# Start-up phase of the hybrid block: load order and modelled load latency, PE warm-up, broadcast of the norm gain, splitting of the v weights, interleaving of the first h blocks with the v projection, and ordering of the Strassen-type operand preparation

A Trainium2 kernel in Tile, reviewed for correctness before it was run.

## The reference

~~~python
import jax, jax.numpy as jnp
from jax import lax
import numpy as np
D_MODEL = 1024
BATCH = 1
SEQ = 1024
DEPTH = 1
CHUNK = 64
N_HEADS_SB = 8
HEAD_DIM_SB = 64
D_SB = N_HEADS_SB * HEAD_DIM_SB
N_GROUPS_SGU = 8
GROUP_DIM_SGU = 64
D_SGU = N_GROUPS_SGU * GROUP_DIM_SGU
SGU_CHUNK = 128
Q_BLOCK = 128
EPS = 1e-6
IN_WIDTHS = (D_SB, D_SB, D_SB, D_SB, D_SGU, D_SGU, D_SGU, D_MODEL, D_MODEL)
D_IN = 4 * D_SB + 3 * D_SGU + 2 * D_MODEL
kernel_name = 'stickbreak_sgu_gated_hybrid'
def rmsnorm(x, g):
    xf = x.astype(jnp.float32)
    y = xf * lax.rsqrt(jnp.mean(xf * xf, axis=-1, keepdims=True) + EPS)
    return (y * g.astype(jnp.float32)).astype(x.dtype)
def split_points():
    pts, acc = [], 0
    for w in IN_WIDTHS[:-1]:
        acc += w
        pts.append(acc)
    return pts
def stick_breaking_attention(q, k, v):
    b, s, h, dh = q.shape
    scale = dh ** -0.5
    qf = q.astype(jnp.float32).transpose(0, 2, 1, 3) * scale
    kf = k.astype(jnp.float32).transpose(0, 2, 1, 3)
    vf = v.astype(jnp.float32).transpose(0, 2, 1, 3)
    outs = []
    for start in range(0, s, Q_BLOCK):
        end = start + Q_BLOCK
        qb = qf[:, :, start:end]
        kb = kf[:, :, :end]
        vb = vf[:, :, :end]
        z = jnp.einsum('bhqd,bhkd->bhqk', qb, kb)
        t_idx = start + jnp.arange(Q_BLOCK)[:, None]
        s_idx = jnp.arange(end)[None, :]
        before = s_idx < t_idx
        log_keep = jnp.where(before, jax.nn.log_sigmoid(-z), 0.0)
        log_stick = lax.cumsum(log_keep, axis=3, reverse=True) - log_keep
        log_w = jax.nn.log_sigmoid(z) + log_stick
        w = jnp.where(before, jnp.exp(log_w), 0.0)
        outs.append(jnp.einsum('bhqk,bhkd->bhqd', w, vb))
    o = jnp.concatenate(outs, axis=2)
    return o.transpose(0, 2, 1, 3).astype(q.dtype)
def spatial_gating(u, v, ln_g, ln_b, w_s, b_s):
    b, s, g, c = v.shape
    vf = v.astype(jnp.float32)
    mu = jnp.mean(vf, axis=-1, keepdims=True)
    var = jnp.mean(jnp.square(vf - mu), axis=-1, keepdims=True)
    vn = (vf - mu) * lax.rsqrt(var + EPS) * ln_g.astype(jnp.float32) + ln_b.astype(jnp.float32)
    vn = vn.reshape(b, s // SGU_CHUNK, SGU_CHUNK, g, c)
    pos = jnp.arange(SGU_CHUNK)
    mask = (pos[None, :] // CHUNK) <= (pos[:, None] // CHUNK)
    w = jnp.where(mask[None], w_s.astype(jnp.float32), 0.0)
    mixed = jnp.einsum('gts,bnsgc->bntgc', w, vn) + b_s.astype(jnp.float32).T[None, None, :, :, None]
    return u * mixed.reshape(b, s, g, c).astype(u.dtype)
def setup_inputs(seed: int = 0) -> dict:
    key = jax.random.key(seed)
    ks = jax.random.split(key, 13)
    f32 = jnp.float32
    x = jax.random.normal(ks[0], (BATCH, SEQ, D_MODEL), f32)
    norm_g = 1.0 + 0.1 * jax.random.normal(ks[1], (DEPTH, D_MODEL), f32)
    w_in = jax.random.normal(ks[2], (DEPTH, D_MODEL, D_IN), f32) * D_MODEL ** -0.5
    sgu_ln_g = 1.0 + 0.1 * jax.random.normal(ks[3], (DEPTH, N_GROUPS_SGU, GROUP_DIM_SGU), f32)
    sgu_ln_b = 0.1 * jax.random.normal(ks[4], (DEPTH, N_GROUPS_SGU, GROUP_DIM_SGU), f32)
    w_spatial = jax.random.normal(ks[5], (DEPTH, N_GROUPS_SGU, SGU_CHUNK, SGU_CHUNK), f32) * SGU_CHUNK ** -0.5
    b_spatial = 1.0 + 0.1 * jax.random.normal(ks[6], (DEPTH, N_GROUPS_SGU, SGU_CHUNK), f32)
    w_up_a = jax.random.normal(ks[7], (DEPTH, D_SB, D_MODEL), f32) * D_SB ** -0.5
    w_up_b = jax.random.normal(ks[8], (DEPTH, D_SGU, D_MODEL), f32) * D_SGU ** -0.5
    w_out = jax.random.normal(ks[9], (DEPTH, D_MODEL, D_MODEL), f32) * D_MODEL ** -0.5
    final_norm_g = 1.0 + 0.1 * jax.random.normal(ks[10], (D_MODEL,), f32)
    return {'x': x, 'norm_g': norm_g, 'w_in': w_in, 'sgu_ln_g': sgu_ln_g, 'sgu_ln_b': sgu_ln_b,
            'w_spatial': w_spatial, 'b_spatial': b_spatial, 'w_up_a': w_up_a, 'w_up_b': w_up_b,
            'w_out': w_out, 'final_norm_g': final_norm_g}
def reference(x, norm_g, w_in, sgu_ln_g, sgu_ln_b, w_spatial, b_spatial, w_up_a, w_up_b, w_out, final_norm_g):
    b, s, _ = x.shape
    pts = split_points()
    for l in range(DEPTH):
        h = rmsnorm(x, norm_g[l])
        proj = jnp.einsum('bsd,de->bse', h, w_in[l])
        q, k, v, z_a, u_b, v_b, z_b, g_a, g_b = jnp.split(proj, pts, axis=-1)
        y_a = stick_breaking_attention(
            q.reshape(b, s, N_HEADS_SB, HEAD_DIM_SB),
            k.reshape(b, s, N_HEADS_SB, HEAD_DIM_SB),
            v.reshape(b, s, N_HEADS_SB, HEAD_DIM_SB)).reshape(b, s, D_SB) * jax.nn.silu(z_a)
        y_b = spatial_gating(
            jax.nn.gelu(u_b).reshape(b, s, N_GROUPS_SGU, GROUP_DIM_SGU),
            jax.nn.gelu(v_b).reshape(b, s, N_GROUPS_SGU, GROUP_DIM_SGU),
            sgu_ln_g[l], sgu_ln_b[l], w_spatial[l], b_spatial[l]).reshape(b, s, D_SGU) * jax.nn.silu(z_b)
        p_a = jnp.einsum('bse,ed->bsd', y_a, w_up_a[l])
        p_b = jnp.einsum('bse,ed->bsd', y_b, w_up_b[l])
        merged = jax.nn.sigmoid(g_a) * p_a + jax.nn.sigmoid(g_b) * p_b
        x = x + jnp.einsum('bsd,de->bse', merged, w_out[l])
    return rmsnorm(x, final_norm_g)
_drawn_inputs = setup_inputs
def setup_inputs(seed=0):
    import zlib
    import numpy as np
    out = dict(_drawn_inputs(seed))
    spreads = {}
    factors = {'sgu_ln_g': 3.47, 'sgu_ln_b': 3.425, 'b_spatial': 2.735}
    for name, (base, spread) in spreads.items():
        noise = np.random.default_rng([zlib.crc32(name.encode()), seed]).standard_normal(out[name].shape)
        drawn = base * np.exp(spread * noise) if base else spread * noise
        out[name] = __import__('jax').numpy.asarray(drawn.astype(out[name].dtype))
    for name, factor in factors.items():
        out[name] = (out[name] * factor).astype(out[name].dtype)
    return out
~~~

## The kernel before

This version passed the check below.

~~~python
import heapq
import math
from contextlib import ExitStack
import concourse.bass as bass
import concourse.tile as tile
from concourse import mybir
from concourse.masks import make_identity
from concourse._compat import with_exitstack
F32 = mybir.dt.float32
F32R = mybir.dt.float32r
AF = mybir.ActivationFunctionType
ALU = mybir.AluOpType
AX = mybir.AxisListType
P = 128
S = 1024
D = 1024
KT = 8
EPS = 1e-6
GELU_C = 0.044715
GELU_S = 1.5957691216057308
LAT = 0.5
SCAN = 2.0
class Buf:
    def __init__(self, plan, tag, shape, dt):
        self.plan, self.tag, self.shape, self.dt = plan, tag, tuple(shape), dt
        self.order = None
        self.psum = tag in plan.psum_tags
        self.touched = []
        self.left = 0
        self.held = tag not in plan.slots
        self.tile = None
    def __getitem__(self, idx):
        return View(self, idx if isinstance(idx, tuple) else (idx,))
    @property
    def all(self):
        return View(self, ())
    def ap(self):
        if self.tile is None:
            self.tile = self.plan.make_tile(self)
        return self.tile
class View:
    def __init__(self, buf, idx, post=None):
        self.buf, self.idx, self.post = buf, idx, post
        box = []
        for d, size in enumerate(buf.shape):
            i = idx[d] if d < len(idx) else slice(None)
            if isinstance(i, int):
                box.append((i, i + 1))
            else:
                box.append(i.indices(size)[:2])
        self.box = ((0, 1),) if buf.psum else tuple(box)
        self.n = math.prod(b - a for a, b in box[1:])
    def map(self, fn):
        prev = self.post
        v = View(self.buf, self.idx, (lambda a: fn(prev(a))) if prev else fn)
        return v
    def f32(self):
        return self.map(lambda a: a.bitcast(F32))
    def ap(self):
        a = self.buf.ap()
        if self.idx:
            a = a[self.idx]
        return self.post(a) if self.post else a
def raw_words(v):
    return v.ap().bitcast(F32) if v.buf.dt == F32R else v.ap()
class Task:
    __slots__ = ("eng", "cost", "fn", "bufs", "deps", "users", "idx", "prio", "tail", "waiting", "ready", "end",
                 "shared")
class Plan:
    def __init__(self, tc, make_tile, slots, psum_tags):
        self.tc, self.nc, self.make_tile = tc, tc.nc, make_tile
        self.slots, self.psum_tags = dict(slots), psum_tags
        self.tag_count = {}
        self.tasks = []
        self.offset = 0
    def buf(self, tag, shape=(P, 512), dt=F32):
        return Buf(self, tag, shape, dt)
    def add(self, eng, cost, fn, out, ins, tail=0.0):
        t = Task()
        t.eng, t.cost, t.fn, t.tail = eng, cost, fn, tail
        t.idx = len(self.tasks)
        t.prio = t.idx + (self.offset if eng != "PE" else 0)
        t.shared = eng in ("DVE", "POOL") and len([v for v in ins if v.n > 64 and not v.buf.psum]) > 1
        t.deps, t.users, t.bufs = set(), [], []
        for v, write in [(v, True) for v in out] + [(v, False) for v in ins]:
            b = v.buf
            for box, w, other in b.touched:
                if (w or write) and other is not t and all(a < d and c < e for (a, e), (c, d) in zip(box, v.box)):
                    t.deps.add(other)
            b.touched.append((v.box, write, t))
            if b.order is None:
                b.order = self.tag_count.get(b.tag, 0)
                self.tag_count[b.tag] = b.order + 1
            if b not in t.bufs:
                t.bufs.append(b)
                b.left += 1
        for o in t.deps:
            o.users.append(t)
        self.tasks.append(t)
    def mm(self, out, lhsT, rhs, start, stop, **kw):
        self.add("PE", max(0.109, rhs.n * 0.000417 + 0.0135) * (2 if rhs.buf.dt == F32 else 1),
                 lambda: self.nc.tensor.matmul(out.ap(), lhsT=lhsT.ap(), rhs=rhs.ap(), start=start, stop=stop, **kw),
                 [out], [lhsT, rhs])
    def transpose(self, out, in_, ident):
        self.add("PE", 0.109, lambda: self.nc.tensor.transpose(out=out.ap(), in_=in_.ap(), identity=ident.ap()),
                 [out], [in_, ident])
    def act(self, out, in_, func, scale=1.0, accum=None):
        cost = in_.n * 0.000833 + (0.165 if in_.buf.psum else 0.2) + (0.19 if accum is not None else 0)
        ins, outs = [in_], [out] + ([accum] if accum is not None else [])
        if isinstance(scale, View):
            ins.append(scale)
            cost += 0.093
        def fn():
            kw = {"accum_out": accum.ap()} if accum is not None else {}
            sc = scale.ap() if isinstance(scale, View) else scale
            return self.nc.scalar.activation(out=out.ap(), in_=in_.ap(), func=func, scale=sc, **kw)
        self.add("ACT", cost, fn, outs, ins)
    def act_add(self, out, in_, col, scale=1.0):
        self.add("ACT", in_.n * 0.000833 + 0.25,
                 lambda: self.nc.scalar.activation(out=out.ap(), in_=in_.ap(), func=AF.Identity, bias=col.ap(),
                                                   scale=scale),
                 [out], [in_, col])
    def copy(self, out, in_):
        self.add("ACT", in_.n * 0.000833 + (0.165 if in_.buf.psum else 0.2),
                 lambda: self.nc.scalar.copy(out=out.ap(), in_=in_.ap()), [out], [in_])
    def copy2x(self, out, in_):
        self.add("DVE", in_.n * (0.001042 if in_.buf.psum else 0.00052) + 0.15,
                 lambda: self.nc.vector.tensor_copy(out.ap(), in_.ap()), [out], [in_])
    def tt(self, out, in0, in1, op, eng="DVE"):
        e = self.nc.vector if eng == "DVE" else self.nc.gpsimd
        cost = out.n * 0.001042 + 0.14 if eng == "DVE" else out.n * 0.0024 + 0.06
        self.add(eng, cost, lambda: e.tensor_tensor(out=out.ap(), in0=in0.ap(), in1=in1.ap(), op=op),
                 [out], [in0, in1])
    def stt(self, out, in0, scalar, in1, op0, op1):
        ins = [in0, in1] + ([scalar] if isinstance(scalar, View) else [])
        self.add("DVE", out.n * 0.001042 + 0.2,
                 lambda: self.nc.vector.scalar_tensor_tensor(
                     out=out.ap(), in0=in0.ap(), scalar=scalar.ap() if isinstance(scalar, View) else scalar,
                     in1=in1.ap(), op0=op0, op1=op1), [out], ins)
    def ts(self, out, in0, s1, s2, op0, op1=None, eng="DVE"):
        e = self.nc.vector if eng == "DVE" else self.nc.gpsimd
        cost = out.n * 0.00052 + 0.15 if eng == "DVE" else 0.2
        kw = {"op1": op1} if op1 is not None else {}
        self.add(eng, cost, lambda: e.tensor_scalar(out=out.ap(), in0=in0.ap(), scalar1=s1, scalar2=s2, op0=op0,
                                                    **kw), [out], [in0])
    def reduce(self, out, in_):
        self.add("DVE", in_.n * 0.001042 + 0.15,
                 lambda: self.nc.vector.tensor_reduce(out=out.ap(), in_=in_.ap(), axis=AX.X, op=ALU.add),
                 [out], [in_])
    def scan_mult(self, out, in_, init=None):
        self.add("DVE", in_.n * 0.0021 + 0.15,
                 lambda: self.nc.vector.tensor_tensor_scan(out.ap(), in_.ap(), in_.ap(),
                                                           1.0 if init is None else init.ap(), op0=ALU.mult,
                                                           op1=ALU.bypass),
                 [out], [in_] + ([] if init is None else [init]))
    def scan(self, out, in_, floor, init):
        self.add("DVE", in_.n * 0.0021 + 0.15,
                 lambda: self.nc.vector.tensor_tensor_scan(out.ap(), in_.ap(), floor.ap(), init, op0=ALU.mult,
                                                           op1=ALU.max), [out], [in_, floor])
    def move(self, out, in_):
        self.add("POOL", 0.15, lambda: self.nc.gpsimd.tensor_copy(out.ap(), in_.ap()), [out], [in_])
    def causal(self, v, fill):
        self.add("POOL", 0.6,
                 lambda: self.nc.gpsimd.affine_select(out=v.ap(), in_=v.ap(), pattern=[[-1, P]],
                                                      compare_op=ALU.is_gt, fill=fill, base=0,
                                                      channel_multiplier=1), [v], [v])
    def rsqrt(self, out, in_, nhalf):
        self.tt(out, in_, nhalf, ALU.pow, eng="POOL")
        self.tasks[-1].cost = 0.3 + 0.165 * out.n
    def hi_lo(self, hi, lo, src, eng="DVE"):
        self.copy(hi, src)
        self.tt(lo, src, hi.f32(), ALU.subtract, eng=eng)
    def load(self, out, dram, queue=None):
        q = queue or self.nc.sync
        rows = out.box[0][1] - out.box[0][0]
        view = isinstance(dram, View)
        self.add("DMA", out.n * rows * 4 / 360e3 + 0.02,
                 lambda: q.dma_start(out=raw_words(out), in_=dram.ap() if view else dram), [out], [dram] if view else [],
                 tail=5.0)
    def store(self, dram, in_, queue=None):
        q = queue or self.nc.sync
        view = isinstance(dram, View)
        self.add("DMA", in_.n * P * 4 / 360e3 + 0.02,
                 lambda: q.dma_start(out=dram.ap() if view else dram, in_=raw_words(in_)), [dram] if view else [], [in_],
                 tail=5.0)
    def issue(self):
        now, seq, port = 0.0, 0, 0.0
        events = []
        ready = {}
        busy = {}
        turn = {}
        free = dict(self.slots)
        order = []
        for t in self.tasks:
            t.waiting, t.ready = len(t.deps), 0.0
            busy.setdefault(t.eng, 0.0)
            ready.setdefault(t.eng, [])
            if not t.deps:
                heapq.heappush(ready[t.eng], (t.prio, t.idx, t))
        def can_start(t):
            need = {}
            for b in t.bufs:
                if not b.held:
                    need.setdefault(b.tag, []).append(b.order)
            for tag, orders in need.items():
                nxt = turn.get(tag, 0)
                if free[tag] < len(orders) or sorted(orders) != list(range(nxt, nxt + len(orders))):
                    return False
            return True
        done = 0
        while done < len(self.tasks):
            started = False
            for eng, heap in ready.items():
                if busy[eng] > now + 1e-9:
                    continue
                skipped = []
                pick = None
                while heap:
                    item = heapq.heappop(heap)
                    if can_start(item[2]):
                        pick = item[2]
                        break
                    skipped.append(item)
                for item in skipped:
                    heapq.heappush(heap, item)
                if pick is None:
                    continue
                for b in pick.bufs:
                    if not b.held:
                        b.held = True
                        free[b.tag] -= 1
                        turn[b.tag] = turn.get(b.tag, 0) + 1
                order.append(pick)
                pick.end = now + pick.cost
                if pick.shared:
                    pick.end = port = max(now, port) + pick.cost
                busy[eng] = pick.end
                seq += 1
                heapq.heappush(events, (pick.end, seq, 0, pick))
                done += 1
                started = True
            if started:
                continue
            if not events:
                stuck = [(t.idx, t.eng, [(b.tag, b.order, b.held, turn.get(b.tag, 0), free[b.tag]) for b in t.bufs])
                         for h in ready.values() for _, _, t in sorted(h)[:4]]
                raise RuntimeError(f"no operation can start: {stuck[:12]}")
            now = events[0][0]
            while events and events[0][0] <= now + 1e-9:
                _, _, kind, t = heapq.heappop(events)
                if kind == 1:
                    heapq.heappush(ready[t.eng], (t.prio, t.idx, t))
                elif kind == 2:
                    free[t] += 1
                elif kind == 0:
                    for u in t.users:
                        lag = t.tail if t.eng == "DMA" else 0.0 if u.eng == t.eng else LAT
                        u.ready = max(u.ready, now + lag)
                        u.waiting -= 1
                        if u.waiting == 0:
                            seq += 1
                            heapq.heappush(events, (max(u.ready, now), seq, 1, u))
                    for b in t.bufs:
                        b.left -= 1
                        if b.left == 0 and b.tag in free:
                            seq += 1
                            heapq.heappush(events, (now + t.tail + LAT, seq, 2, b.tag))
        self.length = max(t.end for t in self.tasks)
        for t in order:
            ins = t.fn()
            if t.eng != "DMA":
                self.tc.keep_in_program_order(ins)
PAIRS = ([(4 + p, p) for p in range(4)] + [(12, 13), (14, 15)] + [(28 + 2 * e, 29 + 2 * e) for e in range(8)]
         + [(16, 17), (24, 25), (18, 19), (26, 27), (20, 21), (22, 23)])
KQ, ZA, GATE, U, ZB, VB = 0, 4, 6, (14, 16), (15, 17), (18, 19)
@with_exitstack
def hybrid_block(
    ctx: ExitStack,
    tc: tile.TileContext,
    x: bass.AP,
    norm_g: bass.AP,
    w_pairs: bass.AP,
    w_v: bass.AP,
    sgu_ln_g: bass.AP,
    sgu_ln_b: bass.AP,
    w_spatial: bass.AP,
    b_spatial: bass.AP,
    w_up: bass.AP,
    w_out: bass.AP,
    final_norm_g: bass.AP,
    out: bass.AP,
):
    nc = tc.nc
    const = ctx.enter_context(tc.tile_pool(name="const", bufs=1))
    sb = ctx.enter_context(tc.tile_pool(name="sb", bufs=1))
    dram = ctx.enter_context(tc.tile_pool(name="dram", bufs=1, space=bass.MemoryType.DRAM))
    ps = ctx.enter_context(tc.tile_pool(name="ps", bufs=1, space=bass.MemoryType.PSUM))
    slots = {"T": 14, "k": 6, "r": 5, "ak": 4, "e": 4, "f1": 4, "f2": 6, "a": 7, "b": 8, "os": 2, "s": 16,
             "X": 1, "Y": 1, "Z": 1, "z": 2, "tr": 2, "o": 1}
    psum_tags = {"X", "Y", "Z", "z", "tr", "o"}
    uid = [0]
    def make_tile(b):
        uid[0] += 1
        name = f"{b.tag}{uid[0]}"
        if b.tag == "d":
            return dram.tile(list(b.shape), b.dt, name=name)
        if b.tag == "c":
            return const.tile(list(b.shape), b.dt, name=name)
        pool = ps if b.psum else sb
        return pool.tile(list(b.shape), b.dt, tag=b.tag, name=name, bufs=slots[b.tag])
    pl = Plan(tc, make_tile, slots, psum_tags)
    buf = pl.buf
    def cbuf(shape):
        return buf("c", shape)
    ident = cbuf((P, P))
    make_identity(nc, ident.ap())
    ident = ident.all
    nhalf = cbuf((P, 16))
    nc.vector.memset(nhalf.ap(), -0.5)
    one = cbuf((P, 16))
    nc.vector.memset(one.ap(), 1.0)
    sums = cbuf((P, 16))
    gcol = cbuf((P, 16))
    shift = cbuf((P, 4, P))
    carry = cbuf((P, 64))
    def small(c=1):
        return buf("s", (P, 16))[:, 0:c]
    def blocks(v, k):
        return v.map(lambda a: a.rearrange("p (k c) -> p k c", k=k))
    def half_of(half):
        return slice(half * 512, half * 512 + 512)
    def rms_scale(ss_in, cols):
        ms = small(cols)
        pl.ts(ms, ss_in, EPS, None, ALU.add, eng="POOL")
        r = small(cols)
        pl.rsqrt(r, ms, nhalf[:, 0:cols])
        return r
    QUAD = (P, 4, 512)
    xb = [buf("k", (P, D)) for _ in range(8)]
    gb = buf("T", (P, D))
    wv_raw = [None] * 8
    for i in range(8):
        if i < 6:
            pl.load(xb[i].all, x[i * P:(i + 1) * P, :])
        if i == 0:
            pl.load(gb.all, norm_g.broadcast_to([P, D]))
        if i < 4:
            for kt in (2 * i, 2 * i + 1):
                if kt < 7:
                    wv_raw[kt] = buf("a")
                    pl.load(wv_raw[kt].all, w_v[kt])
    def pair_of(tag="T"):
        return [buf(tag, QUAD, F32R), buf(tag, QUAD, F32R)]
    b11_raw, b21_raw = buf("T", QUAD), buf("T", QUAD)
    hq = {(0, 0): pair_of(), (1, 0): pair_of()}
    wv_hi = [buf("T", QUAD, F32R) for _ in range(2)]
    wv_lo = [buf("f1", dt=F32R) for _ in range(3)] + [buf("f2", dt=F32R) for _ in range(5)]
    b12_raw, t1_raw, t2_raw = buf("T", QUAD), buf("T", QUAD), buf("T", QUAD)
    hq[1, 1] = pair_of()
    b12 = [[buf("r", dt=F32R) for _ in range(4)], [buf("e", dt=F32R) for _ in range(4)]]
    def make_h(i):
        half, cs = i // 4, slice((i % 4) * P, (i % 4) * P + P)
        xt = xb[i]
        if i >= 6:
            pl.load(xt.all, x[i * P:(i + 1) * P, :])
        junk = buf("ak", (P, D), mybir.dt.bfloat16)
        ss = small()
        pl.act(junk.all, xt.all, AF.Square, scale=1.0 / 32, accum=ss)
        r = rms_scale(ss, 1)
        for kq in range(2):
            fs = slice(kq * 512, kq * 512 + 512)
            pl.stt(xt[:, fs], xt[:, fs], r, gb[:, fs], ALU.mult, ALU.mult)
            tr = buf("tr")
            for k in range(4):
                kt = kq * 4 + k
                pl.transpose(tr[:, k * P:(k + 1) * P], xt[:, kt * P:(kt + 1) * P], ident)
            src = blocks(tr.all, 4)
            if half == 0:
                pl.hi_lo(hq[kq, 0][0][:, :, cs], hq[kq, 0][1][:, :, cs], src)
                pl.copy((b11_raw, b21_raw)[kq][:, :, cs], src)
            elif kq == 0:
                pl.copy(b12_raw[:, :, cs], src)
                for k in range(4):
                    ks = slice(k * P, (k + 1) * P)
                    pl.copy(b12[0][k][:, cs], tr[:, ks])
                    pl.tt(b12[1][k][:, cs], tr[:, ks], b12[0][k][:, cs].f32(), ALU.subtract)
                pl.tt(t1_raw[:, :, cs], src, b11_raw[:, :, cs], ALU.subtract)
            else:
                pl.hi_lo(hq[1, 1][0][:, :, cs], hq[1, 1][1][:, :, cs], src)
                pl.tt(t2_raw[:, :, cs], src, t1_raw[:, :, cs], ALU.subtract)
                pl.tt(b12_raw[:, :, cs], src, b12_raw[:, :, cs], ALU.subtract)
    def h_block(i, kt):
        half, cs, kq = i // 4, slice((i % 4) * P, (i % 4) * P + P), kt // 4
        if (kq, half) == (0, 1):
            return b12[0][kt % 4][:, cs], b12[1][kt % 4][:, cs]
        q = hq[kq, half]
        return q[0][:, kt % 4, cs], q[1][:, kt % 4, cs]
    v_all = buf("d", (8, P, 8, P))
    vacc = [0]
    def v_unit(i):
        acc = buf(("X", "Y", "Z", "o")[i % 4])
        n = 0
        for kt in range(KT):
            hh, hl = h_block(i, kt)
            whi, wlo = wv_hi[kt // 4][:, kt % 4, :], wv_lo[kt].all
            for a, b in ((hh, whi), (hl, whi), (hh, wlo)):
                pl.mm(acc.all, a, b, n == 0, n == 23)
                n += 1
        for a in range(2):
            st = buf("b", (P, 4, P), F32R)
            src = blocks(acc[:, a * 256:a * 256 + 256], 4)
            pl.hi_lo(st[:, :, 0:64], st[:, :, 64:128], src)
            pl.store(v_all[i, :, 4 * a:4 * a + 4, :], st.all)
    for i in range(4):
        make_h(i)
        for kt in (2 * i, 2 * i + 1):
            if kt == 7:
                wv_raw[kt] = buf("a")
                pl.load(wv_raw[kt].all, w_v[kt])
            pl.hi_lo(wv_hi[kt // 4][:, kt % 4, :], wv_lo[kt].all, wv_raw[kt].all)
    for i in range(4):
        v_unit(i)
    for i in range(4, 8):
        make_h(i)
    for i in range(4, 8):
        v_unit(i)
    def split_quad(raws):
        hi, lo = pair_of()
        for c in range(2):
            if len(raws) == 1:
                cs = slice(2 * c, 2 * c + 2)
                pl.hi_lo(hi[:, cs, :], lo[:, cs, :], raws[0][:, cs, :])
            else:
                cs = slice(2 * c, 2 * c + 2)
                pl.hi_lo(hi[:, cs, :], lo[:, cs, :], raws[c].all)
        return hi, lo
    t4_raw = [buf("k", (P, 2, 512)) for _ in range(2)]
    for c in range(2):
        cs = slice(2 * c, 2 * c + 2)
        pl.tt(t4_raw[c].all, b21_raw[:, cs, :], t2_raw[:, cs, :], ALU.subtract)
    T = {1: hq[0, 0], 2: hq[1, 0], 3: hq[1, 1]}
    T[5] = split_quad([t1_raw])
    T[6] = split_quad([t2_raw])
    T[7] = split_quad([b12_raw])
    T[4] = split_quad(t4_raw)
    groups = [0]
    def project(g, use, keep=True):
        use_at, pl.offset = pl.offset, -9000
        def after(j, half, v, in_psum):
            pl.offset = use_at
            use(j, half, v, in_psum)
            pl.offset = -9000
        raw = {}
        for q in ((0, 0), (1, 0), (1, 1), (0, 1)):
            raw[q] = buf("a", (P, 4, P))
            pl.load(raw[q].all, w_pairs[g, 2 * q[0] + q[1]].rearrange("p (k e) -> p k e", e=P))
        def parts(v, eng="DVE"):
            hi, lo = buf("b", (P, 4, P), F32R), buf("b", (P, 4, P), F32R)
            pl.hi_lo(hi.all, lo.all, v.all, eng)
            return hi, lo
        def product(i, w, acc, start, stop=True):
            n = 0
            for kt in range(4):
                for a, b in ((w[0], T[i][0]), (w[0], T[i][1]), (w[1], T[i][0])):
                    pl.mm(acc.all, a[:, kt, :], b[:, kt, :], start and n == 0, stop and n == 11,
                          skip_group_check=True)
                    n += 1
        groups[0] += 1
        y, z, xx = buf("XY"[groups[0] % 2]), buf("Z"), buf("YX"[groups[0] % 2])
        s1 = s2 = s4 = buf("a", (P, 4, P))
        w1 = parts(raw[0, 0])
        pl.tt(s1.all, raw[1, 0].all, raw[1, 1].all, ALU.add, eng="POOL")
        w5 = parts(s1)
        product(1, w1, y, True)
        pl.copy(xx.all, y.all)
        pl.tt(s2.all, s1.all, raw[0, 0].all, ALU.subtract)
        product(5, w5, z, True)
        p5 = buf("f2")
        pl.copy(p5.all, z.all)
        w6 = parts(s2)
        product(6, w6, y, False)
        u2 = buf("f2")
        pl.copy(u2.all, y.all)
        w2 = parts(raw[0, 1], "POOL")
        s3 = raw[1, 0]
        pl.tt(s3.all, raw[0, 0].all, raw[1, 0].all, ALU.subtract, eng="POOL")
        product(2, w2, xx, False)
        after(0, 0, xx.all, True)
        w7 = parts(s3)
        product(7, w7, y, False)
        pl.tt(p5.all, y.all, p5.all, ALU.add)
        after(1, 1, p5.all, False)
        pl.tt(s4.all, raw[0, 1].all, s2.all, ALU.subtract)
        w3 = parts(s4)
        product(3, w3, z, False)
        pl.tt(u2.all, z.all, u2.all, ALU.add)
        after(0, 1, u2.all, False)
        w4 = parts(raw[1, 1], "POOL")
        product(4, w4, y, False)
        if keep:
            c21 = buf("f2")
            pl.copy(c21.all, y.all)
            after(1, 0, c21.all, False)
        else:
            after(1, 0, y.all, True)
        pl.offset = use_at
    kq_hi = [buf("d", (2, P, S)) for _ in range(4)]
    kq_lo = [buf("d", (2, P, S)) for _ in range(4)]
    def near(in_psum):
        return "DVE" if in_psum else "POOL"
    def make_kq(p):
        def use(j, half, v, in_psum):
            hi, lo = buf("f2", dt=F32R), buf("f2", dt=F32R)
            pl.hi_lo(hi.all, lo.all, v, near(in_psum))
            pl.store(kq_hi[p][j, :, half_of(half)], hi.all)
            pl.store(kq_lo[p][j, :, half_of(half)], lo.all)
        project(KQ + p, use)
    za = [buf("d", (P, S)) for _ in range(4)]
    def make_za(a):
        def use(j, half, v, in_psum):
            t = buf("f2")
            pl.act(t.all, v, AF.Sigmoid)
            pl.tt(t.all, v, t.all, ALU.mult, eng=near(in_psum))
            pl.store(za[2 * a + j][:, half_of(half)], t.all)
        project(ZA + a, use)
    gates = [buf("d", (P, S)) for _ in range(16)]
    def make_gates(a):
        def use(j, half, v, in_psum):
            t = buf("f2").all if in_psum else v
            pl.act(t, v, AF.Sigmoid)
            pl.store(gates[2 * a + j][:, half_of(half)], t)
        project(GATE + a, use, False)
    y_a = [buf("d", (P, S)) for _ in range(4)]
    def load_head(p, h):
        hs = slice(64 * h, 64 * h + 64)
        kh, kl, q, v = (buf("k", (P, S), F32R), buf("k", (P, S), F32R), buf("k", (P, S), F32R),
                        buf("k", (P, 8, P), F32R))
        for side in range(2):
            pl.load(kh[64 * side:64 * side + 64, :], kq_hi[p][0, hs, :])
        pl.load(q[0:64, :], kq_hi[p][1, hs, :])
        pl.load(q[64:128, :], kq_lo[p][1, hs, :])
        for side in range(2):
            pl.load(kl[64 * side:64 * side + 64, :], kq_lo[p][0, hs, :])
        pl.load(v.all, v_all[:, :, 2 * p + h, :].map(lambda a: a.rearrange("b p c -> p b c")))
        return kh, kl, q, v
    first_one = cbuf((P, 512))
    nc.vector.memset(first_one.ap(), 0.0)
    nc.vector.tensor_copy(first_one.ap()[:, 384:512], ident.ap())
    def attn_row(kh, kl, q, i, c, cr):
        diag = i // 4 == c
        w = (i % 4 + 1) * P if diag else 512
        z = buf("z")[:, 0:w]
        qs, ks = q[:, i * P:(i + 1) * P], slice(512 * c, 512 * c + w)
        pl.mm(z, qs, kh[:, ks], True, False)
        pl.mm(z, qs, kl[:, ks], False, True)
        keep, beta = buf("ak", (P, 544)), buf("r")
        pl.act(keep[:, 0:w], z, AF.Sigmoid, scale=-0.125)
        pl.act(beta[:, 0:w], z, AF.Sigmoid, scale=0.125)
        edge = keep[:, w:w + 1]
        kr = keep[:, 0:w].map(lambda a: a[:, ::-1])
        if diag:
            pl.add("POOL", 0.15, lambda: nc.gpsimd.memset(edge.ap(), 0.0), [edge], [])
            pl.scan(kr, kr, first_one[:, 512 - w:512].map(lambda a: a[:, ::-1]), 0.0)
            if c == 1:
                pl.copy(cr, keep[:, 0:1])
        else:
            pl.copy(edge, cr)
            pl.scan_mult(kr, kr, cr)
        pl.tt(beta[:, 0:w], beta[:, 0:w], keep[:, 1:w + 1], ALU.mult, eng="DVE" if diag else "POOL")
        return beta
    def attn_step(kh, kl, q, v, p, h, ch, os_):
        o = buf("o")
        first = True
        for c in range(ch, -1, -1):
            crs = [carry[:, 8 * (2 * p + h) + ii:8 * (2 * p + h) + ii + 1] for ii in range(4)]
            w = [attn_row(kh, kl, q, 4 * ch + ii, c, crs[ii]) for ii in range(4)]
            for j in range(4):
                i0 = j if c == ch else 0
                off = i0 * P
                tr = buf("tr")
                for ii in range(i0, 4):
                    pl.transpose(tr[:, ii * P:(ii + 1) * P], w[ii][:, j * P:(j + 1) * P], ident)
                wh, wl = buf("e", dt=F32R), buf("e", dt=F32R)
                pl.hi_lo(wh[:, off:512], wl[:, off:512], tr[:, off:512])
                va = v[:, 4 * c + j, :]
                pl.mm(o[:, off:512], va, wh[:, off:512], first, False)
                pl.mm(o[:, off:512], va, wl[:, off:512], False, c == 0 and j == 3)
                first = False
        mine, other = slice(64 * h, 64 * h + 64), slice(64 - 64 * h, 128 - 64 * h)
        pl.copy(os_[mine, :], o[other, :])
        pl.tt(os_[mine, :], o[mine, :], os_[mine, :], ALU.add)
        if h == 1:
            g = buf("f1")
            pl.load(g.all, za[p][:, half_of(ch)])
            pl.tt(os_.all, os_.all, g.all, ALU.mult, eng="POOL")
            if p < 3:
                pl.store(y_a[p][:, half_of(ch)], os_.all)
    pl.load(gcol[:, 0:4], sgu_ln_g)
    def mix_weights(e):
        raw = buf("a", (P, 2, P))
        pl.load(raw.all, w_spatial[:, 2 * e:2 * e + 2, :])
        cut = raw[64:128, :, 0:64]
        pl.add("DVE", 0.25, lambda: nc.vector.memset(cut.ap(), 0.0), [cut], [])
        w = buf("b", (P, 4, P), F32R)
        pl.hi_lo(w[:, 0:2, :], w[:, 2:4, :], raw.all)
        return w
    def gelu_gate(v, tag="f1"):
        t = buf(tag)
        pl.act(t.all, v, AF.Square)
        pl.act_add(t.all, t.all, one[:, 0:1], GELU_C)
        pl.tt(t.all, t.all, v, ALU.mult)
        pl.act(t.all, t.all, AF.Sigmoid, scale=GELU_S)
        return t
    uz = [buf("d", (P, S)) for _ in range(4)]
    u = [buf("d", (P, S)) for _ in range(4)]
    y_b = [buf("d", (P, S)) for _ in range(4)]
    def make_u(a):
        def use(j, half, v, in_psum):
            t = gelu_gate(v)
            pl.tt(t.all, t.all, v, ALU.mult, eng=near(in_psum))
            pl.store(u[2 * a + j][:, half_of(half)], t.all)
        project(U[a], use)
    def make_zb(a):
        def use(j, half, v, in_psum):
            t = buf("f1")
            pl.act(t.all, v, AF.Sigmoid)
            pl.tt(t.all, t.all, v, ALU.mult, eng=near(in_psum))
            us = buf("f1")
            pl.load(us.all, u[2 * a + j][:, half_of(half)])
            pl.tt(us.all, us.all, t.all, ALU.mult, eng="POOL")
            pl.store(uz[2 * a + j][:, half_of(half)], us.all)
        project(ZB[a], use)
    def wide(v):
        return v.map(lambda a: a.unsqueeze(2).broadcast_to([P, 8, 64]))
    def make_shift(e, ws):
        lnb = buf("f1", (P, 4, P))
        pl.load(lnb[:, 0, :], sgu_ln_b.rearrange("o g c -> o (g c)")[:, e * P:(e + 1) * P].broadcast_to([P, P]))
        for gl in range(2):
            pl.load(lnb[64 * gl:64 * gl + 64, 1, :], b_spatial[2 * e + gl].unsqueeze(0).broadcast_to([64, P]))
        hl = buf("e", (P, 4, P), F32R)
        hi, lo = hl[:, 0, :], hl[:, 1, :]
        pl.hi_lo(hi, lo, lnb[:, 0, :])
        acc = buf("o")
        for n, (w, b) in enumerate(((0, hi), (0, lo), (1, hi))):
            pl.mm(acc[:, 0:256], b, ws[:, 2 * w:2 * w + 2, :], n == 0, n == 2)
        for gl in range(2):
            rows = slice(64 * gl, 64 * gl + 64)
            pl.tt(shift[rows, e, :], acc[rows, gl * P:gl * P + P], lnb[rows, 1, :], ALU.add)
    def make_vb(a):
        ws = {}
        def use(j, half, v, in_psum):
            e = 2 * a + j
            if j not in ws:
                ws[j] = mix_weights(e)
                make_shift(e, ws[j])
            t = gelu_gate(v, "r")
            pl.tt(t.all, t.all, v, ALU.mult, eng=near(in_psum))
            tr = buf("tr")
            for n in range(4):
                pl.transpose(tr[:, n * P:(n + 1) * P], t[:, n * P:(n + 1) * P], ident)
            t3 = blocks(t.all, 8)
            mu = small(8)
            pl.reduce(mu, blocks(tr.all, 8))
            pl.stt(t3, wide(mu), -1.0 / 64, blocks(tr.all, 8), ALU.mult, ALU.add)
            sq = buf("f1")
            pl.act(sq.all, t.all, AF.Square, scale=0.125)
            vs = small(8)
            pl.reduce(vs, blocks(sq.all, 8))
            r = rms_scale(vs, 8)
            pl.tt(t3, t3, wide(r), ALU.mult)
            hi, lo = buf("e", (P, 4, P), F32R), buf("e", (P, 4, P), F32R)
            pl.hi_lo(hi.all, lo.all, blocks(t.all, 4))
            mx = buf("ak", (P, 4, P))
            acc = buf("o")
            for gl in range(2):
                g = 2 * e + gl
                cs = slice(gl * 64, gl * 64 + 64)
                av = acc[:, gl * 256:gl * 256 + 256].map(lambda a: a.rearrange("p (n c) -> p n c", c=64))
                for n, (w, b) in enumerate(((0, hi), (0, lo), (1, hi))):
                    pl.mm(av, ws[j][:, 2 * w + gl, :], b[:, :, cs], gl == 0 and n == 0, gl == 1 and n == 2, skip_group_check=True)
            pl.copy(mx.all.map(lambda a: a.rearrange("p n (g c) -> p g n c", c=64)),
                    acc.all.map(lambda a: a.rearrange("p (g n c) -> p g n c", g=2, c=64)))
            tm = buf("z")
            for n in range(4):
                pl.transpose(tm[:, n * P:(n + 1) * P], mx[:, n, :], ident)
            m4 = mx.all
            pl.stt(m4, blocks(tm.all, 4), gcol[:, e:e + 1],
                   shift[:, e, :].map(lambda a: a.unsqueeze(1).broadcast_to([P, 4, P])), ALU.mult, ALU.add)
            us = buf("f1")
            pl.load(us.all, uz[e][:, half_of(half)])
            pl.tt(us.all, us.all, mx.all.map(lambda a: a.rearrange("p n c -> p (n c)")), ALU.mult, eng="POOL")
            pl.store(y_b[e][:, half_of(half)], us.all)
        project(VB[a], use)
    def ahead(fn, *args):
        pl.offset = -6000
        fn(*args)
        pl.offset = 0
    sums_of = {}
    def head(p, h):
        parts = load_head(p, h)
        for ch in range(2):
            if h == 0:
                sums_of[p, ch] = buf("os")
            attn_step(*parts, p, h, ch, sums_of[p, ch])
    ORDER = ("u0 kq0 zb0 vb0 +za0 +u1 zb1 vb1 h0 +g2 kq1 h1 h2 g4 h3 +kq3 "
             "+g0 +kq2 h4 +za1 g5 g6 g3 h5 h6 h7 g1 +g7")
    groups_of = {"kq": make_kq, "u": make_u, "zb": make_zb, "vb": make_vb, "za": make_za, "g": make_gates}
    for word in ORDER.split():
        name = word.strip("+0123456789")
        n = int(word[-1])
        if name == "h":
            head(n // 2, n % 2)
        else:
            (ahead if word[0] == "+" else lambda fn, k: fn(k))(groups_of[name], n)
    ys = {}
    def load_y(br, half):
        yh, yl = pair_of()
        for p in range(4):
            if br == 0 and p == 3:
                raw = sums_of[p, half]
            else:
                raw = buf("a")
                pl.load(raw.all, (y_a, y_b)[br][p][:, half_of(half)])
            pl.hi_lo(yh[:, p, :], yl[:, p, :], raw.all)
        ys[br, half] = (yh, yl)
    accs = [0]
    def acc_buf(tags):
        accs[0] += 1
        return buf(tags[accs[0] % len(tags)])
    def up_weights(br, e, hi, lo):
        raw = buf("a", (P, 4, P))
        pl.load(raw.all, w_up[e, br].rearrange("p (k e) -> p k e", e=P))
        pl.hi_lo(hi, lo, raw.all)
        return hi, lo
    def up(br, e, half, w, tags, use):
        t = buf("f2")
        pl.load(t.all, gates[8 * br + e][:, half_of(half)])
        acc = acc_buf(tags)
        n = 0
        for kt in range(4):
            for a, b in ((0, 0), (0, 1), (1, 0)):
                pl.mm(acc.all, sub(w[a], slice(kt * P, (kt + 1) * P)), ys[br, half][b][:, kt, :], n == 0, n == 11)
                n += 1
        pl.tt(t.all, acc.all, t.all, ALU.mult)
        use(e, half, t)
    def sub(v, fs):
        return View(v.buf, v.idx[:-1] + (fs,)) if len(v.idx) > 1 else v.buf[:, fs]
    merged_b = [buf("d", (P, S)) for _ in range(8)]
    def up_b():
        for half in range(2):
            load_y(1, half)
        for e in range(8):
            w = up_weights(1, e, buf("b", (P, 512), F32R).all, buf("b", (P, 512), F32R).all)
            for half in range(2):
                up(1, e, half, w, "XYZ", lambda e, half, t: pl.store(merged_b[e][:, half_of(half)], t.all))
    ahead(up_b)
    m_hi, m_lo = [], []
    for e in range(8):
        if e < 6:
            mt = buf("T", (P, 2, S), F32R)
            m_hi.append(mt[:, 0, :])
            m_lo.append(mt[:, 1, :])
        else:
            m_hi.append(buf("k", (P, S), F32R).all)
            m_lo.append(buf("k", (P, S), F32R).all)
    wo = [[], []]
    wo_tags = ["r"] * 4 + ["e"] * 4 + ["ak"] * 2 + ["f1"] * 2
    def wo_parts(kt, c):
        raw = buf("a")
        pl.load(raw.all, w_out[kt, :, c * 512:c * 512 + 512])
        if c == 0:
            if kt < 6:
                hi, lo = [buf(tag, dt=F32R).all for tag in wo_tags[2 * kt:2 * kt + 2]]
            else:
                t = buf("k", (P, 2, 512), F32R)
                hi, lo = t[:, 0, :], t[:, 1, :]
        else:
            hi, lo = wo1[kt // 4][0][:, kt % 4, :], wo1[kt // 4][1][:, kt % 4, :]
        pl.hi_lo(hi, lo, raw.all)
        wo[c].append((hi, lo))
    wa = [buf("T", QUAD, F32R) for _ in range(4)]
    wa = [up_weights(0, e, wa[e // 2][:, 2 * (e % 2), :], wa[e // 2][:, 2 * (e % 2) + 1, :]) for e in range(8)]
    def merge(e, half, t):
        fs = half_of(half)
        t1 = buf("f2")
        pl.load(t1.all, merged_b[e][:, fs])
        pl.tt(t.all, t.all, t1.all, ALU.add)
        pl.hi_lo(sub(m_hi[e], fs), sub(m_lo[e], fs), t.all)
    def up_a(half, tags):
        load_y(0, half)
        for e in range(8):
            up(0, e, half, wa[e], tags, merge)
    TAGS = ("X", "Y", "Z", "z", "z", "o")
    ahead(up_a, 0, "XYZ")
    up_a(1, TAGS)
    for e in range(8):
        wo_parts(e, 0)
    wo1 = [pair_of(), pair_of()]
    for kt in range(KT):
        wo_parts(kt, 1)
    fg = [buf("b"), buf("b")]
    for c in range(2):
        pl.load(fg[c].all, final_norm_g[c * 512:c * 512 + 512].unsqueeze(0).broadcast_to([P, 512]))
    res = {}
    for c in range(2):
        for a in range(2):
            t = buf("T", (P, 4, 512))
            for i in range(4):
                res[c, 4 * a + i] = t[:, i, :]
            for n in range(2):
                r0 = (4 * a + 2 * n) * P
                pl.load(t[:, 2 * n:2 * n + 2, :],
                        x[r0:r0 + 256, c * 512:c * 512 + 512].rearrange("(b p) d -> p b d", p=P))
    def out_unit(i, c, n0, n1, ss):
        acc = acc_buf(TAGS)[:, 0:n1 - n0]
        n = 0
        for kt in range(KT):
            whi, wlo = wo[c][kt]
            for a, b in ((m_hi, whi), (m_hi, wlo), (m_lo, whi)):
                pl.mm(acc, sub(a[kt], slice(i * P, (i + 1) * P)), sub(b, slice(n0, n1)) if len(b.idx) else
                      b.buf[:, n0:n1], n == 0, n == 23)
                n += 1
        rs = sub(res[c, i], slice(n0, n1))
        pl.tt(rs, acc, rs, ALU.add)
        junk = buf("f2")
        pl.act(junk[:, 0:n1 - n0], rs, AF.Square, scale=1.0 / 32, accum=ss)
    for i in range(8):
        si = sums[:, i:i + 1]
        out_unit(i, 0, 0, 512, si)
        pl.ts(si, si, EPS, None, ALU.add, eng="POOL")
        rs = res[0, i]
        pl.tt(rs, rs, fg[0].all, ALU.mult, eng="POOL")
    for i in range(8):
        si = sums[:, i:i + 1]
        orow = out[i * P:(i + 1) * P, :]
        cuts = (0, 512) if i < 7 else (0, 256, 512)
        for n0, n1 in zip(cuts, cuts[1:]):
            ss = small()
            out_unit(i, 1, n0, n1, ss)
            pl.tt(si, si, ss, ALU.add)
        r = small()
        pl.rsqrt(r, si, nhalf[:, 0:1])
        r0, r1 = res[0, i], res[1, i]
        pl.act(r0, r0, AF.Copy, scale=r)
        pl.store(orow[:, 0:512], r0, nc.scalar)
        pl.stt(r1, r1, r, fg[1].all, ALU.mult, ALU.mult)
        pl.store(orow[:, 512:1024], r1)
    pl.issue()
def kernel(**inputs):
    import numpy as _np
    import concourse.bacc as _bacc
    from concourse.bass_utils import run_bass_kernel_spmd as _run
    nc = _bacc.Bacc("TRN2", target_bir_lowering=False, num_devices=1, dynamic_dma_scratch_size=1024)
    given = {n: _np.asarray(a) for n, a in inputs.items()}
    w_in = given["w_in"].reshape(8, P, 44, P)
    pairs = _np.stack([_np.stack([w_in[4 * kh:4 * kh + 4, :, t].transpose(1, 0, 2).reshape(P, 512)
                                  for t in ts for kh in range(2)]) for ts in PAIRS])
    laid = {
        "x": given["x"].reshape(1024, 1024),
        "norm_g": given["norm_g"],
        "w_pairs": pairs,
        "w_v": given["w_in"].reshape(8, P, 5632)[:, :, 1024:1536],
        "sgu_ln_g": given["sgu_ln_g"][0].reshape(4, P).T,
        "sgu_ln_b": given["sgu_ln_b"],
        "w_spatial": given["w_spatial"][0].transpose(2, 0, 1),
        "b_spatial": given["b_spatial"][0],
        "w_up": _np.stack([given[n][0].reshape(4, P, 8, P).transpose(2, 1, 0, 3).reshape(8, P, 512)
                           for n in ("w_up_a", "w_up_b")], axis=1),
        "w_out": given["w_out"].reshape(8, P, 1024),
        "final_norm_g": given["final_norm_g"],
    }
    arrays, args = {}, {}
    for name, a in laid.items():
        a = _np.ascontiguousarray(a)
        arrays[f"in_{name}_dram"] = a
        args[name] = nc.dram_tensor(f"in_{name}_dram", a.shape, mybir.dt.from_np(a.dtype),
                                    kind="ExternalInput").ap()
    o = nc.dram_tensor("out_0_dram", (1024, 1024), F32, kind="ExternalOutput").ap()
    with tile.TileContext(nc) as tc:
        hybrid_block(tc, out=o, **args)
    r = _run(nc, [arrays], core_ids=[0])
    return r.results[0]["out_0_dram"].reshape(1, 1024, 1024)
~~~

## The change

The change shortens the opening of the kernel. It keeps TensorE busy with throwaway matmuls and transposes while the first loads arrive, and it loads a single row of `norm_g` and broadcasts it into PSUM with a one-row matmul against ones instead of a 128-row DMA. The v weights are split on VectorE and GpSimd instead of ScalarE, their loads are re-paced under a shorter modelled latency, and `make_h(4)` runs before `v_unit(3)`. The last v stores are staged in `ak`, and the `t4_raw` work gets its own early priority.

~~~diff
--- before.py
+++ after.py
@@ -169,15 +169,15 @@
         self.tasks[-1].cost = 0.3 + 0.165 * out.n
     def hi_lo(self, hi, lo, src, eng="DVE"):
         self.copy(hi, src)
         self.tt(lo, src, hi.f32(), ALU.subtract, eng=eng)
-    def load(self, out, dram, queue=None):
+    def load(self, out, dram, queue=None, tail=5.0):
         q = queue or self.nc.sync
         rows = out.box[0][1] - out.box[0][0]
         view = isinstance(dram, View)
         self.add("DMA", out.n * rows * 4 / 360e3 + 0.02,
                  lambda: q.dma_start(out=raw_words(out), in_=dram.ap() if view else dram), [out], [dram] if view else [],
-                 tail=5.0)
+                 tail=tail)
     def store(self, dram, in_, queue=None):
         q = queue or self.nc.sync
         view = isinstance(dram, View)
         self.add("DMA", in_.n * P * 4 / 360e3 + 0.02,
@@ -311,8 +311,10 @@
     pl = Plan(tc, make_tile, slots, psum_tags)
     buf = pl.buf
     def cbuf(shape):
         return buf("c", shape)
+    shift = cbuf((P, 4, P))
+    nc.vector.memset(shift.ap()[:, 0, :], 1.0)
     ident = cbuf((P, P))
     make_identity(nc, ident.ap())
     ident = ident.all
     nhalf = cbuf((P, 16))
@@ -320,9 +322,8 @@
     one = cbuf((P, 16))
     nc.vector.memset(one.ap(), 1.0)
     sums = cbuf((P, 16))
     gcol = cbuf((P, 16))
-    shift = cbuf((P, 4, P))
     carry = cbuf((P, 64))
     def small(c=1):
         return buf("s", (P, 16))[:, 0:c]
     def blocks(v, k):
@@ -338,18 +339,23 @@
     QUAD = (P, 4, 512)
     xb = [buf("k", (P, D)) for _ in range(8)]
     gb = buf("T", (P, D))
     wv_raw = [None] * 8
-    for i in range(8):
-        if i < 6:
-            pl.load(xb[i].all, x[i * P:(i + 1) * P, :])
+    idle = buf("o")
+    for n in range(7):
+        pl.mm(idle[:, 0:P], shift[:, 0, :], shift[:, 0, :], True, True)
+    START = 2.2
+    g_rows = [buf("z") for _ in range(2)]
+    for i in range(6):
+        pl.load(xb[i].all, x[i * P:(i + 1) * P, :], tail=START)
         if i == 0:
-            pl.load(gb.all, norm_g.broadcast_to([P, D]))
-        if i < 4:
-            for kt in (2 * i, 2 * i + 1):
-                if kt < 7:
-                    wv_raw[kt] = buf("a")
-                    pl.load(wv_raw[kt].all, w_v[kt])
+            pl.load(gb[0:1, :], norm_g, tail=START)
+            for c in range(2):
+                pl.mm(g_rows[c].all, shift[0:1, 0, :], gb[0:1, half_of(c)], True, True)
+        for kt in ((0, 1), (2, 3, 4, 5), (6, 7), ())[i] if i < 4 else ():
+            if kt < 7:
+                wv_raw[kt] = buf("a")
+                pl.load(wv_raw[kt].all, w_v[kt], tail=START)
     def pair_of(tag="T"):
         return [buf(tag, QUAD, F32R), buf(tag, QUAD, F32R)]
     b11_raw, b21_raw = buf("T", QUAD), buf("T", QUAD)
     hq = {(0, 0): pair_of(), (1, 0): pair_of()}
@@ -361,20 +367,23 @@
     def make_h(i):
         half, cs = i // 4, slice((i % 4) * P, (i % 4) * P + P)
         xt = xb[i]
         if i >= 6:
-            pl.load(xt.all, x[i * P:(i + 1) * P, :])
+            pl.load(xt.all, x[i * P:(i + 1) * P, :], tail=START)
         junk = buf("ak", (P, D), mybir.dt.bfloat16)
         ss = small()
         pl.act(junk.all, xt.all, AF.Square, scale=1.0 / 32, accum=ss)
         r = rms_scale(ss, 1)
         for kq in range(2):
             fs = slice(kq * 512, kq * 512 + 512)
-            pl.stt(xt[:, fs], xt[:, fs], r, gb[:, fs], ALU.mult, ALU.mult)
+            pl.stt(xt[:, fs], xt[:, fs], r, g_rows[kq].all, ALU.mult, ALU.mult)
             tr = buf("tr")
             for k in range(4):
                 kt = kq * 4 + k
                 pl.transpose(tr[:, k * P:(k + 1) * P], xt[:, kt * P:(kt + 1) * P], ident)
+            if i == 0 and kq == 1:
+                for k in range(8):
+                    pl.transpose(idle[:, 0:P], xt[:, 512:512 + P], ident)
             src = blocks(tr.all, 4)
             if half == 0:
                 pl.hi_lo(hq[kq, 0][0][:, :, cs], hq[kq, 0][1][:, :, cs], src)
                 pl.copy((b11_raw, b21_raw)[kq][:, :, cs], src)
@@ -406,22 +415,26 @@
             for a, b in ((hh, whi), (hl, whi), (hh, wlo)):
                 pl.mm(acc.all, a, b, n == 0, n == 23)
                 n += 1
         for a in range(2):
-            st = buf("b", (P, 4, P), F32R)
+            st = buf("b" if i < 6 else "ak", (P, 4, P), F32R)
             src = blocks(acc[:, a * 256:a * 256 + 256], 4)
             pl.hi_lo(st[:, :, 0:64], st[:, :, 64:128], src)
             pl.store(v_all[i, :, 4 * a:4 * a + 4, :], st.all)
     for i in range(4):
         make_h(i)
-        for kt in (2 * i, 2 * i + 1):
+        for kt in ((0, 1), (2, 3, 4, 5), (6, 7), ())[i]:
             if kt == 7:
                 wv_raw[kt] = buf("a")
-                pl.load(wv_raw[kt].all, w_v[kt])
-            pl.hi_lo(wv_hi[kt // 4][:, kt % 4, :], wv_lo[kt].all, wv_raw[kt].all)
+                pl.load(wv_raw[kt].all, w_v[kt], tail=START)
+            hi = wv_hi[kt // 4][:, kt % 4, :]
+            pl.copy2x(hi, wv_raw[kt].all)
+            pl.tt(wv_lo[kt].all, wv_raw[kt].all, hi.f32(), ALU.subtract, eng="POOL")
     for i in range(4):
+        if i == 3:
+            make_h(4)
         v_unit(i)
-    for i in range(4, 8):
+    for i in range(5, 8):
         make_h(i)
     for i in range(4, 8):
         v_unit(i)
     def split_quad(raws):
@@ -433,17 +446,19 @@
             else:
                 cs = slice(2 * c, 2 * c + 2)
                 pl.hi_lo(hi[:, cs, :], lo[:, cs, :], raws[c].all)
         return hi, lo
+    T = {1: hq[0, 0], 2: hq[1, 0], 3: hq[1, 1]}
+    T[5] = split_quad([t1_raw])
+    T[6] = split_quad([t2_raw])
+    T[7] = split_quad([b12_raw])
+    pl.offset = -12000
     t4_raw = [buf("k", (P, 2, 512)) for _ in range(2)]
     for c in range(2):
         cs = slice(2 * c, 2 * c + 2)
         pl.tt(t4_raw[c].all, b21_raw[:, cs, :], t2_raw[:, cs, :], ALU.subtract)
-    T = {1: hq[0, 0], 2: hq[1, 0], 3: hq[1, 1]}
-    T[5] = split_quad([t1_raw])
-    T[6] = split_quad([t2_raw])
-    T[7] = split_quad([b12_raw])
     T[4] = split_quad(t4_raw)
+    pl.offset = 0
     groups = [0]
     def project(g, use, keep=True):
         use_at, pl.offset = pl.offset, -9000
         def after(j, half, v, in_psum):
~~~

## The check

The check is the build for the chip, then a run in the instruction-level simulator with its race detector on. The run must end, and the outputs must be finite and agree with the reference within bounds. The ways it can end:

A. it passes
B. a data race: two accesses to the same memory (SBUF, PSUM or DRAM) that nothing orders, a PSUM bank conflict among them
C. a semaphore race: a wait that different increments can meet, or an increment or clear that is not ordered with a wait and can change what the wait sees
D. deadlock or hang: instructions wait on each other for ever, whether the build finds the cycle, the simulator stops, or the run times out
E. NaN or inf turns up in an output or on the way
F. wrong values: finite, but they differ from the reference by more than the check allows
G. a read of memory that was never written or still holds another tile's data, or an access out of bounds
H. the build refuses the kernel: no space, an operand or instruction that the hardware rules do not allow, or a check of the builder such as low-precision accumulation
I. the chip stops the program with an error

## The review, before the run

**Slots and planner deadlock (highest risk).** `issue()` hands out each tag's slots in first-touch order and skips blocked tasks.

- **T (14 slots).** The first 14 tiles are `gb`, `b11_raw`, `b21_raw`, four `hq`, two `wv_hi`, `b12_raw`, `t1_raw`, `t2_raw` and `hq[1, 1]`'s pair, so they fit without a release.
  - `t4_raw` now follows `T[7] = split_quad([b12_raw])` in program order. Read strictly in sequence, T7 would need 6 + T5 2 + T6 2 + `b12_raw`, `b21_raw`, `t2_raw` + 2 = 15 tiles.
  - The planner does not run in sequence. The `t4_raw` subtractions need only `b21_raw`, `t2_raw` and two `k` slots. They are next in `k`'s turn after `xb[7]`, and they carry `pl.offset = -12000`.
  - They therefore run and free `b21_raw`, and `t2_raw` goes once T6 is split. T7 and T4 then fit: 6 + 8 = 14. The emitted order is valid for Tile.
- **o (1 slot).** `idle` is order 0 and is last written in `make_h(0)`. `v_unit(3)` takes the slot next, and nothing in `make_h(0)` waits for it.
- **z (2 slots).** `g_rows` hold both until `make_h(7)`. The next z users are `tm` and `attn_row`, which depend on projections and so come after every `make_h`.
- **a (7 slots).** `wv_raw[0..6]` fill them, and kt 7 loads after earlier ones are consumed. The tuples `(0, 1), (2, 3, 4, 5), (6, 7), ()` cover each kt once in both loops.
- **k (6 slots).** `xb[0..5]` load up front. 6 and 7 wait for earlier blocks, as before.
- **ak (4 slots).** The eight `junk` tiles precede the four `st` tiles of `v_unit(6)` and `v_unit(7)`. At 2048 bytes each they fit under the 2176-byte `(P, 544)` tile, so SBUF does not grow.

**PSUM.** X, Y, Z, o, two z and two tr make 8 banks, unchanged. `g_rows` are written by PE with start and stop set, then read by `stt`, and Tile orders the two. That instruction has one PSUM tensor input, within the limit the Trainium skill's PSUM page gives for VectorE. `idle` is written only by PE and never read.

**Uninitialised reads.** Only row 0 of `gb` is loaded, and only `gb[0:1, half_of(c)]` is read. The ones in `shift[:, 0, :]` come from a full 128-partition memset, and Tile orders that memset before the matmuls. `make_shift` later overwrites e = 0, and the recorded reads of `shift` give it a write-after-read dependency. The idle transposes read `xt[:, 512:640]` after the kq = 1 `stt`.

**Operand rules.** The broadcast is K = 1, M = 128, N = 512 in fp32, which is one bank and within the 512-column limit. `norm_g` is (1, 1024) and matches `gb[0:1, :]`.

**v weight split.** `copy2x` writes an F32R tile with `tensor_copy` from fp32. DVE already wrote F32R outputs in `hi_lo`, and POOL did too in `parts(v, "POOL")`. `lo` is formed from the stored `hi.f32()`, so any rounding difference is compensated. All POOL operands are in SBUF.

**Order of h and v.** `v_unit(3)` reads only `hq[kq, 0]`, which `make_h(0..3)` complete. `v_unit(4)` onward still follows `make_h(4..7)`. `b12`, `t1_raw` and `t2_raw` keep their formulas.

**DMA.** The shorter `tail` changes only the planner's clock; Tile still supplies the real waits. The v stores still fill every `v_all` block.

**Numerics.** Multiplying by 1.0 and summing one term preserves the gain. No other arithmetic changes.

**Least trusted place.** The T turn around T7 and the late `t4_raw` deserves the least trust, with the DVE copy into F32R after it. Both close on the lines above.

Chances: A 90%, B 1%, C 1%, D 3%, E 0.5%, F 1.5%, G 1%, H 2%, I 0%.

Forecast: A

## The result

The version passed the check. It also gave the right result on a Trainium2 chip.

## Which parts matter

Each of these was run through the same check:

- the change without its part at lines 315 to 324 (from `ident = cbuf((P, P))`) of the kernel before: read memory that it had not written, or went out of bounds ("RuntimeError: Attempt to read data for sbuf tensor c6_79 (id: 10) accessed memory that's uninitialized")

## Why

The evidence is one pass of the check, one right result on a chip, and one run with a part left out. The rest rests on reading the code.

**The ones in `shift`.** The warm-up matmuls use `shift[:, 0, :]` for both operands, over all 128 partitions and 128 columns. The broadcast uses `shift[0:1, 0, :]`. Both run long before `make_shift` fills the tile.
- The only earlier writer is `nc.vector.memset(shift.ap()[:, 0, :], 1.0)`. It covers exactly the slice that is read, and Tile orders it before the matmuls.
- The run without the part at lines 315 to 324 has no such memset. It stopped with "Attempt to read data for sbuf tensor c6_79 (id: 10) accessed memory that's uninitialized".
- The name counts out to `shift`. Before `issue()`, `ident`, `nhalf`, `one` and `first_one` take numbers 1 to 4. The first issued task is an idle matmul, whose `out.ap()` takes 5 and whose `lhsT.ap()` takes 6.
- A memset of row 0 alone would serve the broadcast and still leave the idle matmuls reading unwritten rows. A fill other than 1.0 would scale `norm_g`. Both not run.
- The later overwrite in `make_shift` is recorded against these reads, because `add` lists `shift` among the operands of each matmul.

**The gain row.** `pl.load(gb[0:1, :], norm_g, tail=START)` writes one partition, and only `gb[0:1, half_of(c)]` is read. Each product is one term times 1.0. `stt` then takes `xt` from SBUF and `g_rows[kq]` from PSUM, so it has one PSUM tensor input.

**The z slots.** `g_rows` hold both until `make_h(7)`, and nothing in `make_h` needs a `z` slot.
- The next user in turn is `tm` in `make_vb`. It reads `mx`, copied from an `acc` on tag `o`. That slot comes after `v_unit(7)`, which reads what `make_h(7)` writes.
- Had `g_rows` used `tr`, the first `tr` of `make_h(0)` would wait for slots held until `make_h(7)`, and the planner would raise `no operation can start`. Not run.

**The o slot.** `idle` is first in turn and ends with the eight transposes in `make_h(0)`. `v_unit(3)` takes the slot next, and no part of `make_h(0)` waits for it.

**The T slots.** The first 14 tiles fill the tag.
- T5 fits once `gb` and `b11_raw` are released. T6 fits once `wv_hi` and `t1_raw` are.
- That leaves one free slot, and T7 needs two. `b21_raw` and `t2_raw`, which the `t4_raw` subtractions and the T6 split release, give T7 its second slot and T4 its first. The T7 split then releases `b12_raw` for T4's second.
- Those subtractions sit later in the text, but they draw from `k` and do not wait for T7. Six `hq` tiles and eight split tiles then make exactly 14.
- Had `t4_raw` used tag `T`, its turn would come after T7's and the planner would be stuck. Not run.
- The offset of -12000 sets priority only. `issue()` skips blocked tasks, so the reading does not make it necessary. Not run.

**The v weights.** `lo` is formed from `hi.f32()` as stored, so the pair stays consistent whichever engine rounds. The two loops use the same tuples, and each `kt` occurs once.

The evidence does not settle whether the idle work or the new `tail` gains any time. No other part was left out separately.

## On a chip

A simulator pass alone leaves open real engine timing and the state of PSUM left by an earlier kernel, which the Trainium skill's PSUM page says persists within a process. Here the version also gave the right result on a Trainium2 chip. That settles correctness for the run made; it shows nothing about timing.

## The review in hindsight

The forecast was right. The deciding steps were the slot count on `T` and the check of uninitialised reads. The count found that T7 read in sequence needs 15 tiles, then saw that `t4_raw` draws from `k` and can run ahead of it. The other line, "The ones in `shift[:, 0, :]` come from a full 128-partition memset", names the very part whose removal made the run stop.

One argument was thinner than its conclusion. The review says the next z users "depend on projections and so come after every `make_h`". The first quarter of a projection, `after(0, 0, xx.all, True)`, multiplies only T1 and T2 among the T operands. Those come from `make_h(0)` to `make_h(3)`. What puts `tm` after `make_h(7)` is the turns on shared tags: on `o` behind `v_unit(7)`, and on `X` and `Y` behind the earlier projections `u0`, `kq0` and `zb0`, which need T4 to T7. So the conclusion holds. Even without those turns, `tm` would only wait, since no `make_h` waits for it.

The least trust went to T7 and the DVE copy into F32R. The one run with a part left out shows one place where the change depends on a new write: the early reader of `shift`.

## What to carry to other kernels

When a change adds warm-up work or a broadcast that borrows a buffer filled much later, find the first write of exactly the bytes the new reader takes. In the run above, dropping that write stopped the kernel with an uninitialised read, although the warm-up results are never used. A matmul reads every partition and column of its operands, so the fill must cover the whole slice.
